# A change to a kernel

A Trainium2 kernel in Tile for eight cores. Each change is traced through the code before it is run; then its result is given, and at the end why.

## The reference

~~~python
import jax, jax.numpy as jnp
from jax import lax
import numpy as np
D_MODEL = 2048
BATCH = 1
SEQ = 512
DEPTH = 1
CHUNK = 64
D_MIX = D_MODEL
D_CONV = D_MIX // 2
CONV_GROUPS = 8
CONV_WIDTH = 3
D_GLA_V = D_MIX - D_CONV
GLA_HEADS = 4
GLA_DV = D_GLA_V // GLA_HEADS
GLA_DK = GLA_DV // 2
D_GLA_K = GLA_HEADS * GLA_DK
GATE_RANK = 16
GATE_NORMALIZER = 16.0
D_FF = 4 * D_MODEL
EPS = 1e-6
IN_SIZES = (D_CONV, D_CONV, D_CONV, D_GLA_K, D_GLA_K, D_GLA_V, D_GLA_V, GATE_RANK)
D_IN = sum(IN_SIZES)
kernel_name = "hymba_conv_gla_sqrelu_block"
def rmsnorm(x, g):
    xf = x.astype(jnp.float32)
    y = xf * lax.rsqrt(jnp.mean(xf * xf, axis=-1, keepdims=True) + EPS)
    return (y * g.astype(jnp.float32)).astype(x.dtype)
def group_rms(x, groups):
    xf = x.astype(jnp.float32).reshape(x.shape[:-1] + (groups, x.shape[-1] // groups))
    xf = xf * lax.rsqrt(jnp.mean(xf * xf, axis=-1, keepdims=True) + EPS)
    return xf.reshape(x.shape)
def short_conv_mixer(b_gate, c_gate, h, conv_w, conv_g):
    seq = h.shape[1]
    u = c_gate * h
    up = jnp.pad(u, ((0, 0), (CONV_WIDTH - 1, 0), (0, 0)))
    conv = sum(up[:, k:k + seq, :] * conv_w[:, k] for k in range(CONV_WIDTH))
    y = b_gate * conv
    return (group_rms(y, CONV_GROUPS) * conv_g.astype(jnp.float32)).astype(h.dtype)
def gla_chunk_causal(q, k, v, log_a):
    bsz, seq, nh, dk = q.shape
    dv = v.shape[-1]
    nc = seq // CHUNK
    f32 = jnp.float32
    q = q.astype(f32).reshape(bsz, nc, CHUNK, nh, dk) * (dk ** -0.5)
    k = k.astype(f32).reshape(bsz, nc, CHUNK, nh, dk)
    v = v.astype(f32).reshape(bsz, nc, CHUNK, nh, dv)
    la = log_a.astype(f32).reshape(bsz, nc, CHUNK, nh, dk)
    b_cum = jnp.cumsum(la, axis=2)
    b_end = b_cum[:, :, -1:]
    k_dec = k * jnp.exp(b_end - b_cum)
    kv = jnp.einsum('bnshk,bnshv->bnhkv', k_dec, v)
    decay = jnp.exp(b_end[:, :, 0])
    def step(state, xs):
        q_c, dec_c, kv_c = xs
        state = dec_c[..., None] * state + kv_c
        o_c = jnp.einsum('bthk,bhkv->bthv', q_c, state)
        return state, o_c
    s0 = jnp.zeros((bsz, nh, dk, dv), f32)
    xs = (jnp.moveaxis(q, 1, 0), jnp.moveaxis(decay, 1, 0), jnp.moveaxis(kv, 1, 0))
    _, o = lax.scan(step, s0, xs)
    return jnp.moveaxis(o, 0, 1).reshape(bsz, seq, nh, dv)
def setup_float32(seed: int = 0) -> dict:
    key = jax.random.key(0)
    ks = jax.random.split(key, 14)
    f32 = jnp.float32
    nrm = lambda k, shape, s: jax.random.normal(k, shape, f32) * s
    gain = lambda k, shape: 1.0 + 0.02 * jax.random.normal(k, shape, f32)
    return {
        "x": jax.random.normal(ks[0], (BATCH, SEQ, D_MODEL), f32),
        "norm1_g": gain(ks[1], (DEPTH, D_MODEL)),
        "w_in": nrm(ks[2], (DEPTH, D_MODEL, D_IN), D_MODEL ** -0.5),
        "w_gate_up": nrm(ks[3], (DEPTH, GATE_RANK, D_GLA_K), GATE_RANK ** -0.5),
        "b_gate": nrm(ks[4], (DEPTH, D_GLA_K), 0.1),
        "conv_w": nrm(ks[5], (DEPTH, D_CONV, CONV_WIDTH), CONV_WIDTH ** -0.5),
        "conv_norm_g": gain(ks[6], (DEPTH, D_CONV)),
        "gla_norm_g": gain(ks[7], (DEPTH, GLA_DV)),
        "w_out": nrm(ks[8], (DEPTH, D_MIX, D_MODEL), D_MIX ** -0.5),
        "norm2_g": gain(ks[9], (DEPTH, D_MODEL)),
        "w_ff1": nrm(ks[10], (DEPTH, D_MODEL, D_FF), D_MODEL ** -0.5),
        "w_ff2": nrm(ks[11], (DEPTH, D_FF, D_MODEL), D_FF ** -0.5),
        "norm_f_g": gain(ks[12], (D_MODEL,)),
    }
def reference_float32(x, norm1_g, w_in, w_gate_up, b_gate, conv_w, conv_norm_g, gla_norm_g,
              w_out, norm2_g, w_ff1, w_ff2, norm_f_g):
    bsz, seq, _ = x.shape
    split_at = [int(i) for i in np.cumsum(IN_SIZES)[:-1]]
    for l in range(DEPTH):
        u = rmsnorm(x, norm1_g[l])
        z = u @ w_in[l]
        cb, cc, ch, q, k, v, og, a_low = jnp.split(z, split_at, axis=-1)
        y_conv = short_conv_mixer(cb, cc, ch, conv_w[l], conv_norm_g[l])
        log_a = jax.nn.log_sigmoid(a_low @ w_gate_up[l] + b_gate[l]) / GATE_NORMALIZER
        o = gla_chunk_causal(q.reshape(bsz, seq, GLA_HEADS, GLA_DK),
                             k.reshape(bsz, seq, GLA_HEADS, GLA_DK),
                             v.reshape(bsz, seq, GLA_HEADS, GLA_DV),
                             log_a.reshape(bsz, seq, GLA_HEADS, GLA_DK))
        o = o * lax.rsqrt(jnp.mean(o * o, axis=-1, keepdims=True) + EPS)
        o = o * gla_norm_g[l].astype(jnp.float32) * jax.nn.silu(
            og.astype(jnp.float32).reshape(bsz, seq, GLA_HEADS, GLA_DV))
        y_gla = o.reshape(bsz, seq, D_GLA_V).astype(x.dtype)
        y = jnp.concatenate([y_conv, y_gla], axis=-1)
        x = x + y @ w_out[l]
        h = rmsnorm(x, norm2_g[l])
        x = x + jnp.square(jax.nn.relu(h @ w_ff1[l])) @ w_ff2[l]
    return rmsnorm(x, norm_f_g)
_drawn_inputs = setup_float32
def setup_float32(seed=0):
    import zlib
    import numpy as np
    out = dict(_drawn_inputs(seed))
    spreads = {}
    factors = {'b_gate': 3.608,
     'conv_norm_g': 4.672,
     'gla_norm_g': 7.89,
     'norm2_g': 3.511,
     'norm_f_g': 2.913}
    for name, (base, spread) in spreads.items():
        noise = np.random.default_rng([zlib.crc32(name.encode()), seed]).standard_normal(out[name].shape)
        drawn = base * np.exp(spread * noise) if base else spread * noise
        out[name] = __import__('jax').numpy.asarray(drawn.astype(out[name].dtype))
    for name, factor in factors.items():
        out[name] = (out[name] * factor).astype(out[name].dtype)
    return out
def setup_inputs():
    return {k: jnp.asarray(v).astype(jnp.bfloat16) for k, v in setup_float32(0).items()}
def reference(**inputs):
    out = reference_float32(**{k: v.astype(jnp.float32) for k, v in inputs.items()})
    return jax.tree.map(lambda v: v.astype(jnp.bfloat16), out)
~~~

## The kernel

This version passes the check below. Parts that the changes do not touch are left out, as marked.

~~~python
# ... lines 1 to 4 stand in the diff
C4 = ("core_b", "hbm")
BF = mybir.dt.bfloat16
F32 = mybir.dt.float32
ACT = mybir.ActivationFunctionType
OP = mybir.AluOpType
EPS = 1e-6
def input_shard_spec():
    return {
        "w_gate_up": (None, None, C4),
        "b_gate": (None, C4),
# ... lines 15 to 22 left out
def kernel(tc, ins, outs):
# ... lines 24 to 27 left out
    w_in = ins["w_in"][0].rearrange("(k p) n -> p k n", p=128)
    with tc.sbuf_pool(name="sb", bufs=1) as sb, tc.sbuf_pool(name="wk", bufs=2) as wk, tc.tile_pool(
        name="ps", bufs=1, space=bass.MemoryType.PSUM
    ) as pp:
        def bank(tag, bufs, dt=F32, n=512):
            return pp.tile([128, n], dt, name=tag, tag=tag, bufs=bufs)
        nc.scalar.preload_act_table_set("natural_log_exp_and_others")
        def share(tag, shape, name, dt=BF):
            return sb.tile(shape, dt, name=name, tag=tag)
        xs2 = share("x_0", [128, 2, 2048], "x0")
        xs = [xs2[:, i, :] for i in range(2)]
        x_b = sb.tile([128, 512], BF, name="x_b")
        w_qk = share("w2_0", [128, 2, 16, 128], "w_qk")
        w_v = share("w2_1", [128, 16, 256], "w_v")
        w_og = share("w2_2", [128, 16, 256], "w_og")
        w_a = sb.tile([128, 16, 32], BF, name="w_a")
        vec1 = sb.tile([16, 128], BF, name="vec1")
# ... lines 45 to 59 stand in the diff
        wz = sb.tile([128, 256], BF, name="wz")
        nc.vector.memset(wz[:], 0.0)
        nc.vector.memset(identz[:], 0.0)
        def fill_where_zero(t, pattern, base, cm, fill, n):
            g.affine_select(
                out=t, in_=t, pattern=pattern, base=base, channel_multiplier=cm, compare_op=OP.not_equal, fill=fill
            )
        fill_where_zero(ident[:], [[-1, 128]], 0, 1, 1.0, 128)
        col16 = sb.tile([128, 1], F32, name="col16")
# ... lines 69 to 71 left out
        def ldx(i, eng):
            for c in range(2):
                eng.dma_start(
                    out=xs[i][:, c * 1024 : c * 1024 + 1024], in_=x[i * 128 : (i + 1) * 128, c * 1024 : c * 1024 + 1024]
                )
        ldx(1, nc.scalar)
        nc.vector.memset(wg[:], 0.0)
        nc.vector.memset(w_a[:], 0.0)
        with tc.manual_schedule(engines={mybir.EngineType.SP}):
# ... lines 81 to 102 stand in the diff
        def ldb(out, in_):
            d = nc.sync.dma_start(out=out, in_=in_)
            if len(bulk) >= 3:
                after(d, bulk[-3])
            bulk.append(d)
# ... lines 108 to 126 left out
        def load_w2(f, gate=None):
            w2[f] = share(f"w2_{f}", [128, 2, 8, 256], f"w2_{f}")
            for j in range(2):
                for r in (0, 4):
                    d = ldb(w2[f][:, j, r : r + 4], w2_v[f, j, :, r : r + 4])
                    if gate and j + r == 0:
# ... lines 133 to 145 stand in the diff
        nc.vector.memset(ones_f[:], 1.0)
        nc.vector.memset(tri[:], 1.0 / 16)
        g.affine_select(
            out=tri[:], in_=tri[:], pattern=[[-1, 128]], base=0, channel_multiplier=1, compare_op=OP.is_gt, fill=0.0
        )
        g.memset(tri[64:128, 0:64], 0.0)
        nc.vector.memset(blk[:], 0.0)
# ... lines 153 to 160 stand in the diff
                out=bsum[:],
                in_=bsum[:],
                pattern=[[4 * sgn, 32], [0, 4]],
                base=base,
# ... lines 165 to 168 left out
        for j in range(1, 4):
            nc.gpsimd.tensor_copy(out=wg[32 * j : 32 * j + 16, :], in_=wg[0:16, :])
        cols = sb.tile([128, 22], F32, name="cols")
        cw = sb.tile([128, 2, 3], F32, name="cw")
        wps = bank("sm", 4)
# ... lines 174 to 186 stand in the diff
                replica_groups=groups, shared_outs=[dst], sems=1, stream=f"s{next(seq)}"
            ) as cc:
                (recv,) = cc.sems
                inc = cc.remote_dma_broadcast_einops(dst, src, remote_sem=recv, repeat=pattern)
                cc.wait_inc(recv, inc, acquire=[dst])
# ... lines 192 to 196 left out
        def half_b0():
            junk = wk.tile([128, 512], BF, name="junkb", tag="sq")
            ss = wk.tile([128, 1], F32, name="ssq")
            nc.scalar.activation(junk[:], x_b[:], ACT.Square, accum_out=ss[:])
            return ss
        def half_b1(ss):
# ... lines 203 to 248 stand in the diff
            for t in range(2):
                nc.tensor.matmul(ps[:, t * 128 : t * 128 + 128], ones_f[:], dgs[t][:], start=True, stop=True)
            nc.scalar.copy(Rb[:], ps)
        def tr_mm(i, tag):
            pss = []
# ... lines 254 to 262 left out
        def tr_ev(i, pss, kq, act=False):
# ... lines 264 to 278 left out
        def colblock(h, w, mid=None, at=8):
            ps = bank("mm", 4)[:, 0:256]
            for k in range(16):
                if k == at and mid:
# ... lines 283 to 293 stand in the diff
            return pss
        def evac(h, dst, ps, act):
            if h == 0:
                nc.vector.tensor_tensor(out=dst, in0=ps, in1=Rb[:], op=OP.mult)
            elif act:
                nc.scalar.copy(dst, ps)
            else:
                nc.vector.tensor_copy(out=dst, in_=ps)
        def t256(name):
            return wk.tile([128, 256], F32, name=name, tag="t256", bufs=12)
        def t512(name):
            return wk.tile([128, 2, 256], F32, name=name, tag="t512", bufs=2)
        def two(ap):
            return ap.rearrange("p (m t) -> p m t", m=2)
        wv2 = [w_v[:, :, 0:128], w_v[:, :, 128:256]]
        wo2 = [w_og[:, :, 0:128], w_og[:, :, 128:256]]
        qk_s = [sb.tile([128, 2, 256], BF, name=f"qk_s{h}") for h in range(2)]
        v_s = [sb.tile([128, 2, 256], BF, name=f"v_s{h}") for h in range(2)]
        ys = [sb.tile([128, 2, 512], BF, name=f"ys{h}") for h in range(2)]
        S = share("S_X1", [128, 8, 256], "S", F32)
        Sb = {}
        hi_v = pid_v // 4
        def do_v(h, m, mid=None, at=8):
            ps = colblock(h, wv2[m], mid, at)
            evac(h, v_s[h][:, m, :], ps, True)
        def do_qk(h, m, mid=None):
            ps = colblock(h, w_qk[:, m], mid)
# ... lines 321 to 326 stand in the diff
                    mm_u(
# ... lines 328 to 347 stand in the diff
            nc.scalar.activation(tmp[:], tmp[:], ACT.Ln, bias=1.0)
            st[h].update(la=la, G=G, tmp=tmp)
        def gla_la(h):
            la, G, tmp = (st[h][n] for n in ("la", "G", "tmp"))
            nc.vector.scalar_tensor_tensor(out=la[:], in0=G, scalar=0.0, in1=tmp[:], op0=OP.min, op1=OP.subtract)
        def gla_t(h):
            tp = bank("sm", 4, BF, 1024)
            for t in range(2):
                sl = slice(t * 128, t * 128 + 128)
                nc.tensor.transpose(tp[:, 384 * t : 384 * t + 128], qk_s[h][:, 1, sl], ident)
                for m in range(2):
                    nc.tensor.transpose(
                        tp[:, 384 * t + 128 * (m + 1) : 384 * t + 128 * (m + 2)], v_s[h][:, m, sl], ident
                    )
            tp3 = tp[:, 0:768].rearrange("p (t c) -> p t c", t=2)
            vt = wk.tile([128, 2, 256], BF, name="vt")
            nc.scalar.copy(vt[:], tp3[:, :, 128:384])
            st[h].update(vt=vt, tp3=tp3)
        def gla_d(h):
            la, tp3 = st[h]["la"], st[h]["tp3"]
            D = bank("sm", 4)
            nc.tensor.matmul(D[:, 0:256], tri[:], la[:], start=True, stop=True)
            for t in range(2):
                nc.tensor.matmul(
                    D[:, 256 + 2 * t : 258 + 2 * t], la[:, t * 128 : t * 128 + 128], blk[:], start=True, stop=True
                )
            ex = wk.tile([128, 260], F32, name="ex")
            nc.scalar.activation(ex[:], D[:, 0:260], ACT.Exp)
            kd = wk.tile([128, 2, 128], BF, name="kd")
            nc.vector.tensor_tensor(
                out=kd[:], in0=tp3[:, :, 0:128], in1=ex[:, 0:256].rearrange("p (t c) -> p t c", t=2), op=OP.mult
# ... lines 379 to 385 stand in the diff
                nc.tensor.matmul(
                    kvp[c % 2][:, c // 2 * 256 : c // 2 * 256 + 256],
                    kd[r0 : r0 + 64, c // 2, :],
                    vt[r0 : r0 + 64, c // 2, :],
# ... lines 390 to 395 stand in the diff
                src = kvp[c % 2][:, c // 2 * 256 : c // 2 * 256 + 256]
                if n == 0:
                    nc.vector.tensor_copy(out=S[:, 0, :], in_=src)
                else:
                    nc.vector.scalar_tensor_tensor(
# ... lines 401 to 403 left out
                        in1=src,
                        op0=OP.mult,
                        op1=OP.add,
                    )
                if c % 2:
# ... lines 409 to 422 stand in the diff
                    eng.tensor_tensor(
                        out=dst[:],
                        in0=U[:, m, o + j : o + j + 256],
                        in1=cw[:, m, j : j + 1].broadcast_to([128, 256]),
                        op=OP.mult,
# ... lines 428 to 443 left out
        def gla_o(h):
            op = bank("sm", 4)
            for c in range(4):
                for m in range(2):
                    nc.tensor.matmul(
                        op[:, m * 256 + c * 64 : m * 256 + c * 64 + 64],
                        st[h]["Sb"][:, c, m * 128 : m * 128 + 128],
                        qk_s[h][:, 0, c * 64 : c * 64 + 64],
                        start=True,
                        stop=True,
                    )
            sq = wk.tile([128, 2, 256], BF, name="osq", tag="sq")
            nc.scalar.activation(sq[:], two(op[:]), ACT.Square)
            st[h].update(op=op, osq=sq)
        def gla_n(h):
# ... lines 459 to 468 stand in the diff
                    in0=op[:, m * 256 : m * 256 + 256],
                    scalar=cols[:, 20 + m : 21 + m],
                    in1=ro[:],
                    op0=OP.mult,
                    op1=OP.mult,
                )
# ... lines 475 to 517 stand in the diff
        x1g = [sb.tile([128, 2, 256], BF, name=f"x1g{h}") for h in range(2)]
        x1r = [sb.tile([128, 2, 256], BF, name=f"x1r{h}") for h in range(2)]
        ss1 = [sb.tile([128, 2], F32, name=f"ss1_{h}") for h in range(2)]
# ... lines 521 to 554 stand in the diff
            xall[h] = share(f"gat{2 - 2 * h}", [128, 8, 2, 256], f"xall{h}")
            allgather(xall[h][:], x1g[h][:], "R p c f -> S p R c f")
        def resid(h):
            tp = bank("sm", 4, BF, 1024)
# ... lines 559 to 563 left out
            X = X1[:, 2 * h : 2 * h + 2, :]
            nc.vector.tensor_copy(out=X, in_=tp[:, 0:512].rearrange("p (t c) -> p t c", t=2))
            for t in range(2):
                junk = wk.tile([128, 256], BF, name="junk2", tag="csq")
                nc.scalar.activation(junk[:], X[:, t, :], ACT.Square, accum_out=ss1[h][:, t : t + 1])
            allgather(ss8[h][:], ss1[h][:], "R p c -> S p R c")
        def resid_b(h):
# ... lines 571 to 573 left out
            nc.vector.tensor_scalar(
                out=r2[h][:], in0=r2[h][:], scalar1=1.0 / 2048, scalar2=EPS, op0=OP.mult, op1=OP.add
            )
            nc.vector.reciprocal(out=r2[h][:], in_=r2[h][:])
# ... lines 578 to 589 stand in the diff
                        w1[fp][:, k, j * 128 : j * 128 + 128],
                        xall[h][:, k // 2, k % 2, :],
                        start=k == 0,
                        stop=k == 15,
                    )
# ... lines 595 to 601 stand in the diff
        ftags = ["gat1", "gat2", "gat0", "gat1"]
        def p4(i, cs=slice(0, 256)):
            h, t = i // 2, i % 2
            ps = bank("mm", 4)[:, cs]
            for fp in range(4):
                for j in range(2):
                    for r in range(8):
                        nc.tensor.matmul(
                            ps,
                            aall[h][fp][:, r, j, t * 128 : t * 128 + 128],
                            w2[fp][:, j, r, cs],
                            start=fp + j + r == 0,
# ... lines 614 to 710 stand in the diff
            gla_la(1)
# ... lines 712 to 727 stand in the diff
            p3(0, 1)
            p2(1)
            e2(1)
            p3(0, 2)
# ... lines 732 to 735 left out
            p3(1, 1)
            p3(1, 2)
            p3(1, 3)
            resid_b(1)
            fa = {}
# ... lines 741 to 756 stand in the diff
~~~

## The check

Each version is built for the chip and then run in the instruction-level simulator with its race detector on. The run must end, and the outputs must be finite and agree with the reference within bounds. A version can fail by a data race, a semaphore race, a deadlock, NaN or inf, wrong values, a read of memory that it has not written, or a refusal by the build. The simulator fills memory that was never written with NaN and refuses most reads of bytes that still belong to an earlier tile. Tile gives a tile its slot at its first write; tiles of one tag take their slots in the order in which the code first writes them, while other ready work may be reordered; a deadlock over slots is found when the kernel is built.

## Change 1, to the kernel above

~~~diff
--- before.py
+++ after.py
@@ -1,4 +1,3 @@
-import math
 from concourse import mybir
 import concourse.bass as bass
 C8 = ("core_a", "core_b", "hbm")
@@ -45,15 +44,14 @@
         vec = sb.tile([6, 128], BF, name="vec")
         cw_b = sb.tile([128, 2, 3], BF, name="cw_b")
         wg = sb.tile([128, 128], BF, name="wg")
-        bg = sb.tile([1, 128], BF, name="bg")
         gf_b = sb.tile([128, 256], BF, name="gf_b")
         x_own = sb.tile([128, 4, 256], BF, name="x_own")
         w_o = share("w_o", [128, 16, 256], "w_o")
         w1 = [share(f"w1_{i}", [128, 16, 256], f"w1_{i}") for i in range(4)]
         w2 = {}
-        def ldw(dst, off, n):
-            for s in (0, 8):
-                nc.sync.dma_start(out=dst[:, s : s + 8, :], in_=w_in[:, s : s + 8, bass.ds(off, n)])
+        def ldw(dst, off, n, step=8):
+            for s in range(0, 16, step):
+                nc.sync.dma_start(out=dst[:, s : s + step, :], in_=w_in[:, s : s + step, bass.ds(off, n)])
         g = nc.gpsimd
         identz = sb.tile([128, 384], BF, name="identz")
         ident = identz[:, 128:256]
@@ -81,22 +79,21 @@
             ldx(0, nc.sync)
             pid = nc.sync.partition_id()
             hi = pid // 4
-            ldw(w_v, 4096 - hi * 3072 + (pid % 4) * 256, 256)
-            nc.sync.dma_start(out=w_a[:, :, 0:16], in_=w_in[:, :, 6144:6160])
-            ldw(w_qk[:, 1], 3584 - hi * 1408 + (pid % 4) * (hi * 128 + 128), 128)
-            nc.sync.dma_start(out=wg[0:16, :], in_=ins["w_gate_up"][0])
-            nc.sync.dma_start(out=bg[:], in_=ins["b_gate"][:, :])
-            nc.sync.dma_start(out=wg[16:17, :], in_=ins["b_gate"][:, :])
+            ldw(w_v, 4096 - hi * 3072 + (pid % 4) * 256, 256, 4)
             nc.sync.dma_start(
                 out=x_b[:], in_=x[bass.ds(pid * 32 + 256, 32), :].rearrange("t (j c) -> (t j) c", j=4)
             )
+            ldw(w_qk[:, 1], 3584 - hi * 1408 + (pid % 4) * (hi * 128 + 128), 128)
+            nc.sync.dma_start(out=w_a[:, :, 0:16], in_=w_in[:, :, 6144:6160])
+            nc.sync.dma_start(out=wg[0:16, :], in_=ins["w_gate_up"][0])
+            nc.sync.dma_start(out=wg[16:17, :], in_=ins["b_gate"][:, :])
+            ldw(w_og, 5120 - hi * 5120 + (pid % 4) * 256, 256)
         pid_v = nc.vector.partition_id()
         ldw(w_qk[:, 0], 3072 - hi * 1024 + (pid % 4) * (hi * 128 + 128), 128)
         nc.sync.dma_start(out=vec[0:2, :], in_=ins["norm2_g"][0].rearrange("(k p) -> k p", p=128))
         nc.sync.dma_start(out=vec[2:4, :], in_=ins["conv_norm_g"][0].rearrange("(k p) -> k p", p=128))
         nc.sync.dma_start(out=vec[4:6, :], in_=ins["gla_norm_g"][0].rearrange("(k p) -> k p", p=128))
         nc.sync.dma_start(out=cw_b[:], in_=ins["conv_w"][0].rearrange("(m p) k -> p m k", p=128))
-        ldw(w_og, 5120 - hi * 5120 + (pid % 4) * 256, 256)
         nc.sync.dma_start(out=gf_b[:], in_=ins["norm_f_g"][:].unsqueeze(0).broadcast_to([128, 256]))
         wo_v = ins["w_out"][0].rearrange("(k p) n -> p k n", p=128)
         bulk = []
@@ -133,13 +130,13 @@
                         after(d, gate)
         load_w2(3)
         ones_m = sb.tile([128, 128], BF, name="ones_m")
-        tri = sb.tile([128, 128], F32, name="tri")
-        blk = sb.tile([128, 2], F32, name="blk")
+        tri = sb.tile([128, 128], BF, name="tri")
+        blk = sb.tile([128, 2], BF, name="blk")
         bsum = sb.tile([128, 128], F32, name="bsum")
         epst = sb.tile([128, 1], F32, name="epst")
         U = sb.tile([128, 2, 514], F32, name="U")
-        lns = sb.tile([128, 1], F32, name="lns")
-        ones_b = sb.tile([1, 128], BF, name="ones_b")
+        ones_h = sb.tile([128, 128], BF, name="ones_h")
+        eps2 = sb.tile([128, 1], F32, name="eps2")
         nc.vector.memset(epst[:], EPS)
         nc.vector.memset(ones_m[:], 1.0 / 128)
         ones_f = sb.tile([128, 128], BF, name="ones_f")
@@ -153,8 +150,8 @@
         nc.vector.memset(blk[0:64, 0:1], 1.0 / 16)
         nc.vector.memset(blk[64:128, 1:2], 1.0 / 16)
         nc.vector.memset(U[:, :, 0:2], 0.0)
-        nc.vector.memset(lns[:], -0.5 * math.log(128.0))
-        nc.vector.memset(ones_b[:], 1.0)
+        nc.vector.memset(ones_h[:], 1.0 / 256)
+        nc.vector.memset(eps2[:], 128 * EPS)
         nc.vector.memset(bsum[:], 1.0 / 2048)
         for sgn, base in ((-1, 0), (1, 3)):
             g.affine_select(
@@ -174,13 +171,12 @@
         for _ in range(11):
             nc.tensor.matmul(wps[:, 0:256], wz[:, 0:128], wz[:], start=True, stop=True)
         g1c = cols[:, 0:16]
-        def rs(dst, src, scale, bias=0.0):
-            n = src.shape[0]
-            nc.scalar.activation(dst, src, ACT.Ln, bias=epst[0:n, :], scale=scale)
-            nc.scalar.activation(dst, dst, ACT.Exp, scale=-0.5, bias=bias)
+        def rs(dst, src, eps=epst, scale=1.0):
+            nc.scalar.activation(dst, src, ACT.Ln, bias=eps[:], scale=scale)
+            nc.scalar.activation(dst, dst, ACT.Exp, scale=-0.5)
         uT0 = share("uT_0", [128, 16, 256], "uT0")
-        uT1 = share("uT_1", [128, 8, 16, 32], "uT1")
-        u_b = sb.tile([128, 16, 32], BF, name="u_b")
+        uT1 = share("uT_1", [128, 8, 17, 32], "uT1")
+        u_b = sb.tile([128, 17, 32], BF, name="u_b")
         seq = iter(range(100))
         def allgather(dst, src, pattern):
             with tc.collective(
@@ -203,46 +199,56 @@
             q = bank("sm", 4)[:, 0:1]
             nc.tensor.matmul(q, bsum[:], ss[:], start=True, stop=True)
             r = wk.tile([128, 1], F32, name="rstd")
-            rs(r[:], q, 1.0)
-            dg = wk.tile([128, 128], BF, name="diag", bufs=4)
-            nc.scalar.activation(dg[:], ident[:], ACT.Identity, scale=r[:])
-            return dg
+            rs(r[:], q)
+            return diag(r)
         def half_b2(dg):
             ps = bank("sm", 4)
             for c in range(4):
                 nc.tensor.matmul(
                     ps[:, c * 128 : c * 128 + 128], x_b[:, c * 128 : c * 128 + 128], dg[:], start=True, stop=True
                 )
+            return ps
+        def half_b3(ps):
             nc.vector.tensor_tensor(
-                out=u_b[:].rearrange("p (j c) t -> p c j t", j=4),
+                out=u_b[:, 0:16, :].rearrange("p (j c) t -> p c j t", j=4),
                 in0=ps[:].rearrange("p (c t j) -> p c j t", c=4, j=4),
                 in1=g1c.rearrange("p (j c) -> p c j", j=4).unsqueeze(3).broadcast_to([128, 4, 4, 32]),
                 op=OP.mult,
             )
+        def half_b4():
+            aps = bank("sm", 4)[:, 0:32]
+            for k in range(4):
+                for j in range(4):
+                    nc.tensor.matmul(
+                        aps[32 * j : 32 * j + 32, :],
+                        w_a[:, 4 * j + k, :],
+                        u_b[:, 4 * j + k, :],
+                        start=k == 0,
+                        stop=k == 3,
+                    )
+            return aps
+        def half_b5(aps):
+            nc.vector.tensor_scalar(out=u_b[:, 16, :], in0=aps, scalar1=col16[:], scalar2=None, op0=OP.add)
             allgather(
                 uT1[:].rearrange("p r k t -> p r (k t)"), u_b[:].rearrange("p k t -> p (k t)"), "R p c -> S p R c"
             )
-        def stats_sq(i, n):
+        def sq_act(x, acc):
             junk = wk.tile([128, 2048], BF, name="junk", tag="junk", bufs=2)
-            ss = wk.tile([128, 2], F32, name="ss")
-            nc.scalar.activation(junk[:, 0:n], xs[i][:, 0:n], ACT.Square, accum_out=ss[:, 0:1])
+            nc.scalar.activation(junk[:, 0 : x.shape[1]], x, ACT.Square, accum_out=acc)
+        def sq_dve(x, acc):
+            junk = wk.tile([128, 2048], BF, name="junkv", tag="junk", bufs=2)
             nc.vector.scalar_tensor_tensor(
-                out=junk[:, n:],
-                in0=xs[i][:, n:],
-                scalar=1.0,
-                in1=xs[i][:, n:],
-                op0=OP.mult,
-                op1=OP.mult,
-                accum_out=ss[:, 1:2],
-            )
-            return ss
+                out=junk[:, 0 : x.shape[1]], in0=x, scalar=1.0, in1=x, op0=OP.mult, op1=OP.mult, accum_out=acc
+            )
+        def diag(r):
+            dg = wk.tile([128, 128], BF, name="diag", bufs=4)
+            nc.vector.tensor_scalar(out=dg[:], in0=ident, scalar1=r[:], scalar2=None, op0=OP.mult)
+            return dg
         def stats_r(ss):
             r = wk.tile([128, 1], F32, name="rstd")
-            nc.vector.tensor_reduce(out=r[:], in_=ss[:], axis=mybir.AxisListType.X, op=OP.add)
-            rs(r[:], r[:], 1.0 / 2048)
-            dg = wk.tile([128, 128], BF, name="diag", bufs=4)
-            nc.scalar.activation(dg[:], ident[:], ACT.Identity, scale=r[:])
-            return dg
+            nc.vector.tensor_tensor(out=r[:], in0=ss[:, 0:1], in1=ss[:, 1:2], op=OP.add)
+            rs(r[:], r[:], scale=1.0 / 2048)
+            return diag(r)
         Rb = sb.tile([128, 256], F32, name="Rb")
         def row_rb(dgs):
             ps = bank("sm", 4)[:, 0:256]
@@ -283,11 +289,11 @@
                     mid()
                 mm_u(ps, w[:, k, :], h, k, start=k == 0, stop=k == 15)
             return ps
-        def colblock2(h, ws, mids={}):
+        def colblock2(h, ws, mids={}, step=8):
             pss = [bank("mm", 4)[:, 0:256] for _ in ws]
-            for k0 in (0, 8):
+            for k0 in range(0, 16, step):
                 for i, w in enumerate(ws):
-                    for k in range(k0, k0 + 8):
+                    for k in range(k0, k0 + step):
                         if (k0, i, k - k0) in mids:
                             mids[(k0, i, k - k0)]()
                         mm_u(pss[i], w[:, k, :], h, k, start=k == 0, stop=k == 15)
@@ -321,6 +327,11 @@
             evac(h, qk_s[h][:, m, :], ps, m == 0)
         st = [{}, {}]
         def gla_a(h):
+            if h:
+                aT = wk.tile([128, 256], BF, name="aT")
+                nc.gpsimd.tensor_copy(out=aT[:].rearrange("p (r t) -> p r t", r=8), in_=uT1[:, :, 16, :])
+                st[h]["aT"] = [aT[:, t * 128 : t * 128 + 128] for t in range(2)]
+                return
             aps = bank("sm", 4)[:, 0:256]
             for j in range(4):
                 for k in range(4):
@@ -328,20 +339,15 @@
                         aps[32 * j : 32 * j + 32, :], w_a[:, 4 * j + k, :], h, 4 * j + k, start=k == 0, stop=k == 3
                     )
             aT = wk.tile([128, 256], BF, name="aT")
-            if h == 0:
-                evac(h, aT[:], aps, False)
-            else:
-                nc.vector.tensor_scalar(out=aT[:], in0=aps, scalar1=col16[:], scalar2=None, op0=OP.add)
-            st[h]["aT"] = aT
+            evac(h, aT[:], aps, False)
+            nc.vector.tensor_scalar(out=aT[:], in0=aT[:], scalar1=col16[:], scalar2=None, op0=OP.add)
+            st[h]["aT"] = [aT[:, t * 128 : t * 128 + 128] for t in range(2)]
         def gla_g(h):
             aT = st[h]["aT"]
             G = bank("sm", 4)[:, 0:256]
             for t in range(2):
-                gt = G[:, t * 128 : t * 128 + 128]
-                nc.tensor.matmul(gt, aT[:, t * 128 : t * 128 + 128], wg[:], start=True, stop=h == 1)
-                if h == 0:
-                    nc.tensor.matmul(gt, ones_b[:], bg[:], start=False, stop=True)
-            la = t256("la")
+                nc.tensor.matmul(G[:, t * 128 : t * 128 + 128], aT[t], wg[:], start=True, stop=True)
+            la = wk.tile([128, 256], BF, name="la")
             tmp = t256("tmp")
             nc.scalar.activation(tmp[:], G, ACT.Abs)
             nc.scalar.activation(tmp[:], tmp[:], ACT.Exp, scale=-1.0)
@@ -379,7 +385,7 @@
             )
             st[h].update(ex=ex, kd=kd)
         def gla_s(h):
-            kd, vt, ex = st[h]["kd"], st[h]["vt"], st[h]["ex"]
+            kd, vt = st[h]["kd"], st[h]["vt"]
             kvp = [bank("sm", 4), bank("sm", 4)]
             for c in range(4):
                 r0 = c % 2 * 64
@@ -390,6 +396,9 @@
                     start=True,
                     stop=True,
                 )
+            st[h]["kvp"] = kvp
+        def gla_s2(h):
+            ex, kvp = st[h]["ex"], st[h]["kvp"]
             Sb = wk.tile([128, 4, 256], BF, name=f"Sb{h}", tag="Sb")
             for c in range(4):
                 n = 4 * h + c
@@ -409,14 +418,15 @@
                     nc.scalar.copy(Sb[:, c - 1 : c + 1, :], S[:, n - 1 : n + 1, :])
             st[h]["Sb"] = Sb
         def do_conv(h, m):
-            eng = nc.vector if m else nc.gpsimd
+            pool = m == 1 - h
+            eng = nc.gpsimd if pool else nc.vector
             if h == 0 and m == 1:
                 nc.gpsimd.tensor_copy(out=cw[:], in_=cw_b[:])
             o = 256 * h
             eng.tensor_tensor(out=U[:, m, 2 + o : 258 + o], in0=qk_s[h][:, m, :], in1=v_s[h][:, m, :], op=OP.mult)
             cv = t256(f"cv{h}{m}")
             st[h][f"cv{m}"] = cv
-            if m == 0:
+            if pool:
                 tap = t256("tap")
                 for j in (2, 1, 0):
                     dst = cv if j == 2 else tap
@@ -459,10 +469,10 @@
             op, sq = st[h]["op"], st[h]["osq"]
             sp = bank("sm", 4)[:, 0:256]
             for m in range(2):
-                nc.tensor.matmul(sp, ones_m[:], sq[:, m, :], start=m == 0, stop=m == 1)
+                nc.tensor.matmul(sp, ones_h[:], sq[:, m, :], start=m == 0, stop=m == 1)
             ro = t256("ro")
-            rs(ro[:], sp, 0.5 / 128.0, bias=lns[:])
-            for m in range(2):
+            rs(ro[:], sp, eps2)
+            for m in (1, 0) if h == 0 else (0, 1):
                 oR = t256(f"oR{h}{m}")
                 nc.vector.scalar_tensor_tensor(
                     out=oR[:],
@@ -475,43 +485,41 @@
                 st[h][f"oR{m}"] = oR
         def og_mm(h, m, mid=None, at=8):
             st[h][f"ogps{m}"] = colblock(h, wo2[m], mid, at)
-        def og_p(h, m):
+        def og_e(h, m):
             ps = st[h][f"ogps{m}"]
             if h == 0:
                 og = wk.tile([128, 256], F32, name="ogs", bufs=2)
                 evac(h, og[:], ps, False)
                 ps = og[:]
-            cv = st[h][f"cv{m}"]
             m_ = t256("og_m")
             nc.vector.tensor_scalar(out=m_[:], in0=ps, scalar1=-80.0, scalar2=None, op0=OP.max)
+            nc.scalar.activation(m_[:], m_[:], ACT.Exp, scale=-1.0)
+            st[h][f"og{m}"] = ps, m_
+        def og_c(h, m):
+            ps, cv = st[h][f"og{m}"][0], st[h][f"cv{m}"]
             nc.vector.tensor_tensor(out=cv[:], in0=cv[:], in1=ps, op=OP.mult)
             sq = wk.tile([128, 256], BF, name="csq", tag="csq")
             nc.scalar.activation(sq[:], cv[:], ACT.Square)
-            nc.scalar.activation(m_[:], m_[:], ACT.Exp, scale=-1.0)
-            st[h][f"og{m}"] = ps, m_, sq
-        def og_ms(h, m):
-            ps, m_, sq = st[h][f"og{m}"]
-            cv, oR = st[h][f"cv{m}"], st[h][f"oR{m}"]
+            st[h][f"csq{m}"] = sq
+        def slot(h, m, i):
+            return ys[h][:, bass.ds(i, 1), m * 256 : m * 256 + 256].rearrange("p o t -> p (o t)")
+        def ms_c(h, m):
+            cv = st[h][f"cv{m}"]
             ms = bank("sm", 4)[:, 0:256]
-            nc.tensor.matmul(ms, ones_m[:], sq[:], start=True, stop=True)
+            nc.tensor.matmul(ms, ones_m[:], st[h][f"csq{m}"][:], start=True, stop=True)
             rc = t256("rc")
-            rs(rc[:], ms, 1.0)
-            nc.scalar.activation(m_[:], m_[:], ACT.Ln, bias=1.0)
-            nc.scalar.activation(m_[:], m_[:], ACT.Exp, scale=-1.0)
-            nc.vector.tensor_tensor(out=oR[:], in0=oR[:], in1=ps, op=OP.mult)
+            rs(rc[:], ms)
             nc.vector.scalar_tensor_tensor(
-                out=ys[h][:, bass.ds(1 - hi_v, 1), m * 256 : m * 256 + 256].rearrange("p o t -> p (o t)"),
-                in0=cv[:],
-                scalar=cols[:, 18 + m : 19 + m],
-                in1=rc[:],
-                op0=OP.mult,
-                op1=OP.mult,
-            )
+                out=slot(h, m, 1 - hi_v), in0=cv[:], scalar=cols[:, 18 + m : 19 + m], in1=rc[:], op0=OP.mult, op1=OP.mult
+            )
+        def ms_s(h, m):
+            ps, m_ = st[h][f"og{m}"]
+            nc.vector.tensor_scalar(out=m_[:], in0=m_[:], scalar1=1.0, scalar2=None, op0=OP.add)
+            nc.vector.reciprocal(out=m_[:], in_=m_[:])
+            nc.vector.tensor_tensor(out=m_[:], in0=ps, in1=m_[:], op=OP.mult)
+        def ms_g(h, m):
             nc.vector.tensor_tensor(
-                out=ys[h][:, bass.ds(hi_v, 1), m * 256 : m * 256 + 256].rearrange("p o t -> p (o t)"),
-                in0=oR[:],
-                in1=m_[:],
-                op=OP.mult,
+                out=slot(h, m, hi_v), in0=st[h][f"oR{m}"][:], in1=st[h][f"og{m}"][1][:], op=OP.mult
             )
         yall = {}
         xall = {}
@@ -521,34 +529,36 @@
         ss8 = [sb.tile([128, 8, 2], F32, name=f"ss8_{h}") for h in range(2)]
         r2 = [sb.tile([128, 2], F32, name=f"r2_{h}") for h in range(2)]
         X1 = share("S_X1", [128, 4, 256], "X1", F32)
-        def e1(h):
-            yall[h] = share(f"gat{h}", [128, 8, 2, 256], f"yall{h}")
-            allgather(yall[h][:].rearrange("p r c f -> p r (c f)"), ys[h][:, 0, :], "R p f -> S p R f")
-        def p2(h, mid=None):
-            pms = []
-            for m in range(2):
-                if m and mid:
-                    mid()
-                pm = bank("mm", 4)[:, 0:256]
-                pms.append(pm)
-                for c in range(2):
+        def e1(h, m):
+            if h not in yall:
+                yall[h] = share(f"gat{h}", [128, 2, 8, 256], f"yall{h}")
+            allgather(yall[h][:, m], ys[h][:, 0, m * 256 : m * 256 + 256], "R p f -> S p R f")
+        def p2(h, mids={}, cs=(0, 1)):
+            pms = [bank("mm", 4)[:, 0:256] for _ in range(2)]
+            for i, c in enumerate(cs):
+                for m in range(2):
+                    pm = pms[m]
+                    if (i, m) in mids:
+                        mids[i, m]()
                     for r in range(8):
                         nc.tensor.matmul(
                             pm,
                             w_o[:, (r + 4) % 8 * 2 + c, m * 128 : m * 128 + 128],
-                            yall[h][:, r, c, :],
-                            start=c + r == 0,
-                            stop=False,
+                            yall[h][:, c, r, :],
+                            start=i + r == 0,
+                            stop=i == 1 and r == 7,
                         )
-                for t in range(2):
-                    nc.tensor.matmul(
-                        pm,
-                        x_own[:, 2 * h + t, m * 128 : m * 128 + 128],
-                        identz[:, 128 - 128 * t : 384 - 128 * t],
-                        start=False,
-                        stop=t == 1,
-                    )
-                nc.scalar.activation(x1g[h][:, m, :], pm, ACT.Identity, scale=cols[:, 16 + m : 17 + m])
+                        if i == 0 and r == 0:
+                            for t in range(2):
+                                nc.tensor.matmul(
+                                    pm[:, t * 128 : t * 128 + 128],
+                                    x_own[:, 2 * h + t, m * 128 : m * 128 + 128],
+                                    ident,
+                                    start=False,
+                                    stop=False,
+                                )
+                    if i == 1:
+                        nc.scalar.activation(x1g[h][:, m, :], pm, ACT.Identity, scale=cols[:, 16 + m : 17 + m])
             for m in range(2):
                 nc.vector.tensor_copy(out=x1r[h][:, m, :], in_=pms[m])
         def e2(h):
@@ -578,12 +588,12 @@
         aT2 = [sb.tile([128, 8, 256], BF, name=f"aT2_{h}") for h in range(2)]
         aall = [[], []]
         atags = [["uT_0", "uT_1", "x_0", "w_o"], ["w1_0", "w1_1", "w1_2", "w1_3"]]
-        def p3(h, fp, mid=None):
+        def p3(h, fp, mid=None, at=(1, 0)):
             ps = bank("mm", 4)
             for j in range(2):
                 f = 2 * fp + j
                 for k in range(16):
-                    if mid and j == 1 and k == 0:
+                    if mid and (j, k) == at:
                         mid()
                     nc.tensor.matmul(
                         ps[:, j * 256 : j * 256 + 256],
@@ -595,7 +605,11 @@
             rl = t512("rl")
             nc.scalar.activation(rl[:], two(ps[:]), ACT.Relu)
             e = nc.vector.tensor_tensor(out=aT2[h][:, 2 * fp : 2 * fp + 2, :], in0=rl[:], in1=rl[:], op=OP.mult)
-            al = share(atags[h][fp], [128, 8, 2, 256], f"aall{h}{fp}")
+            if atags[h][fp] == "uT_1":
+                al = share("uT_1", [128, 8 * 17 * 32], f"aall{h}{fp}")[:, 0:4096]
+                al = al.rearrange("p (r j t) -> p r j t", r=8, j=2)
+            else:
+                al = share(atags[h][fp], [128, 8, 2, 256], f"aall{h}{fp}")
             aall[h].append(al)
             allgather(al[:], aT2[h][:, 2 * fp : 2 * fp + 2, :], "R p c f -> S p R c f")
             return e
@@ -614,97 +628,104 @@
                             stop=fp == 3 and j == 1 and r == 7,
                         )
             return ps
-        def p4_x2(i, ps, cs=slice(0, 256)):
+        def p4_x2(i, ps, cs=slice(0, 256), fall=None):
             h, t = i // 2, i % 2
             n = cs.stop - cs.start
             x2 = t256("x2")[:, cs]
             nc.vector.scalar_tensor_tensor(
                 out=x2, in0=ps, scalar=r2[h][:, t : t + 1], in1=X1[:, i, cs], op0=OP.mult, op1=OP.add
             )
-            ss = wk.tile([128, 1], F32, name="ss2")
             fin = wk.tile([128, n + 2], BF, name="fin", tag=f"fin{n}", bufs=2)
             junk = wk.tile([128, 256], BF, name="junk2", tag="csq")[:, cs]
-            nc.scalar.activation(junk, x2, ACT.Square, accum_out=ss[:])
+            nc.scalar.activation(
+                junk, x2, ACT.Square, scale=2048.0**-0.5, accum_out=fin[:, n : n + 2].bitcast(F32)
+            )
             nc.vector.tensor_tensor(out=fin[:, 0:n], in0=x2, in1=gf_b[:, cs], op=OP.mult)
-            nc.vector.tensor_copy(out=fin[:, n : n + 1], in_=ss[:])
-            nc.vector.tensor_tensor(out=fin[:, n + 1 : n + 2], in0=ss[:], in1=fin[:, n : n + 1], op=OP.subtract)
-            fall = share(ftags[i] if cs.start == 0 else "gat2", [128, 8, n + 2], f"fall{i}{cs.start}")
-            allgather(fall[:], fin[:], "R p c -> S p R c")
-            return fall
-        def p4_tot(fall):
-            n = fall.shape[2] - 2
+            allgather(fall, fin[:], "R p c -> S p R c")
+        def p4_out(i, fall):
+            n = fall.shape[3] - 2
             tot = wk.tile([128, 1], F32, name="tot")
+            rf = wk.tile([128, 1], F32, name="rf")
             nc.vector.tensor_reduce(
-                out=tot[:], in_=fall[:, :, n : n + 2], axis=mybir.AxisListType.XY, op=OP.add
-            )
-            return tot
-        def p4_out(i, falls, bias):
-            rf = wk.tile([128, 1], F32, name="rf")
-            nc.scalar.activation(rf[:], p4_tot(falls[-1])[:], ACT.Ln, bias=bias, scale=1.0 / 2048)
-            nc.scalar.activation(rf[:], rf[:], ACT.Exp, scale=-0.5)
+                out=tot[:], in_=fall[:, :, :, n : n + 2].bitcast(F32), axis=mybir.AxisListType.XYZ, op=OP.add
+            )
+            rs(rf[:], tot[:])
             fo = wk.tile([128, 8, 256], BF, name="fo", tag="junk", bufs=2)
-            parts = []
-            c0 = 0
-            for f in falls:
-                n = f.shape[2] - 2
-                parts.append((f, n, c0))
-                c0 += n
-            for f, n, c in parts:
-                nc.scalar.activation(fo[:, 6:8, c : c + n], f[:, 6:8, 0:n], ACT.Identity, scale=rf[:])
-            for a, b in ((0, 4), (4, 6)):
-                for f, n, c in parts:
-                    nc.vector.tensor_scalar(
-                        out=fo[:, a:b, c : c + n], in0=f[:, a:b, 0:n], scalar1=rf[:], scalar2=None, op0=OP.mult
-                    )
-            for c in range(2):
+            def io(a):
+                o = fo[:, a : a + 2, :].rearrange("p r (h c) -> p r h c", c=n)
+                return o, fall[:, :, a : a + 2, 0:n].rearrange("p h r c -> p r h c")
+            def store(a):
                 nc.sync.dma_start(
-                    out=out[0, i * 128 : i * 128 + 128, c * 1024 : c * 1024 + 1024],
-                    in_=fo[:, 4 * c : 4 * c + 4, :].rearrange("p r c -> p (r c)"),
+                    out=out[0, i * 128 : i * 128 + 128, a * 256 : a * 256 + 512],
+                    in_=fo[:, a : a + 2, :].rearrange("p r c -> p (r c)"),
                 )
+            o, f = io(4)
+            nc.scalar.activation(o, f, ACT.Identity, scale=rf[:])
+            for a in (0, 2, 6):
+                o, f = io(a)
+                nc.vector.tensor_scalar(out=o, in0=f, scalar1=rf[:], scalar2=None, op0=OP.mult)
+            for a in (0, 2, 4, 6):
+                store(a)
         order = {mybir.EngineType.PE, mybir.EngineType.Activation, mybir.EngineType.DVE}
         with tc.manual_schedule(engines=order):
             vps = bank("sm", 4, BF, 1024)
             nc.tensor.transpose(vps[:, 0:16], vec1[:], ident[0:16, 0:16])
             nc.vector.tensor_copy(out=cols[:, 0:16], in_=vps[:, 0:16])
+            ss = [wk.tile([128, 2], F32, name="ss") for _ in range(2)]
+            sq_act(xs[0][:, 0:1024], ss[0][:, 0:1])
             t0 = tr_mm(0, "mm")
             t1 = tr_mm(1, "sm")
             tr_ev(0, t0, 0)
             tr_ev(0, t0, 1, True)
             tr_ev(0, t0, 2)
             tr_ev(0, t0, 3)
-            q0 = stats_sq(0, 1536)
             tr_ev(1, t1, 1, True)
             tr_ev(1, t1, 0)
             tr_ev(1, t1, 2)
             tr_ev(1, t1, 3, True)
-            d0 = stats_r(q0)
-            q1 = stats_sq(1, 512)
-            dgs = [d0, stats_r(q1)]
-            pss = colblock2(0, wv2)
+            sq_dve(xs[0][:, 1024:], ss[0][:, 1:2])
+            sq_act(xs[1][:, 0:1280], ss[1][:, 0:1])
+            sq_dve(xs[1][:, 1280:], ss[1][:, 1:2])
+            dgs = [stats_r(ss[0]), stats_r(ss[1])]
+            pss = colblock2(0, wv2, step=4)
+            ssb = half_b0()
             row_rb(dgs)
+            dgb = half_b1(ssb)
+            bps = []
+            ps1 = colblock(0, w_qk[:, 1], lambda: bps.append(half_b2(dgb)))
             for m in range(2):
                 evac(0, v_s[0][:, m, :], pss[m], False)
-            ssb = half_b0()
+            half_b3(bps[0])
+            aps = half_b4()
+            evac(0, qk_s[0][:, 1, :], ps1, False)
+            half_b5(aps)
+            do_conv(0, 1)
             gla_a(0)
-            do_qk(0, 1, lambda: gla_g(0))
-            gla_la(0)
-            do_conv(0, 1)
-            dgb = half_b1(ssb)
-            do_qk(0, 0, lambda: (gla_t(0), gla_d(0)))
-            do_conv(0, 0)
-            half_b2(dgb)
+            gla_t(0)
             vps = bank("sm", 4, BF, 1024)
             nc.tensor.transpose(vps[:, 0:6], vec[:], ident[0:6, 0:6])
             nc.vector.tensor_copy(out=cols[:, 16:22], in_=vps[:, 0:6])
-            pss = colblock2(0, [wo2[1], wo2[0]], {(0, 1, 0): lambda: gla_s(0), (8, 1, 4): lambda: gla_o(0)})
+            gla_g(0)
+            gla_la(0)
+            pss = colblock2(0, [wo2[1], wo2[0]], {(8, 0, 0): lambda: gla_d(0), (8, 1, 0): lambda: gla_s(0)})
             st[0].update(ogps1=pss[0], ogps0=pss[1])
-            og_p(0, 1)
-            og_p(0, 0)
-            do_v(1, 0, lambda: (gla_n(0), og_ms(0, 1)), 6)
+            og_e(0, 1)
+            og_c(0, 1)
+            gla_s2(0)
+            og_e(0, 0)
+            ms_s(0, 1)
+            do_qk(0, 0, lambda: ms_c(0, 1))
+            ms_s(0, 0)
+            do_conv(0, 0)
+            og_c(0, 0)
+            do_v(1, 0, lambda: gla_o(0), 8)
+            do_v(1, 1, lambda: (gla_n(0), ms_c(0, 0)), 6)
             gla_a(1)
-            do_v(1, 1, lambda: og_ms(0, 0), 2)
+            ms_g(0, 1)
+            ms_g(0, 0)
         with tc.manual_schedule(engines={mybir.EngineType.PE}):
-            e1(0)
+            e1(0, 1)
+            e1(0, 0)
             do_qk(1, 1)
             gla_g(1)
             do_conv(1, 1)
@@ -712,16 +733,23 @@
             do_qk(1, 0, lambda: gla_t(1))
             do_conv(1, 0)
             gla_d(1)
-            p2(0, lambda: gla_s(1))
+            p2(0, {(1, 0): lambda: (gla_s(1), gla_s2(1))}, (1, 0))
             e2(0)
             og_mm(1, 0, lambda: gla_o(1))
-            og_p(1, 0)
+            og_e(1, 0)
+            og_c(1, 0)
             gla_n(1)
+            ms_s(1, 0)
+            ms_g(1, 0)
             og_mm(1, 1)
-            og_ms(1, 0)
-            og_p(1, 1)
-            gate = p3(0, 0, lambda: og_ms(1, 1))
-            e1(1)
+            ms_c(1, 0)
+            e1(1, 0)
+            og_e(1, 1)
+            og_c(1, 1)
+            ms_s(1, 1)
+            ms_g(1, 1)
+            gate = p3(0, 0, lambda: ms_c(1, 1), (1, 4))
+            e1(1, 1)
             resid(0)
             load_w2(0, gate)
             load_w2(1)
@@ -741,16 +769,14 @@
             for i in range(3):
                 ps = p4(i)
                 if i:
-                    p4_out(i - 1, [fa[i - 1]], epst[:])
-                fa[i] = p4_x2(i, ps)
+                    p4_out(i - 1, fa[i - 1][:])
+                fa[i] = share(ftags[i], [128, 1, 8, 258], f"fall{i}")
+                p4_x2(i, ps, fall=fa[i][:, 0])
             lo, hi_ = slice(0, 128), slice(128, 256)
+            fa[3] = share(ftags[3], [128, 2, 8, 130], "fall3")
             ps = p4(3, lo)
-            p4_out(2, [fa[2]], epst[:])
-            f0 = p4_x2(3, ps, lo)
+            p4_out(2, fa[2][:])
+            p4_x2(3, ps, lo, fa[3][:, 0])
             ps = p4(3, hi_)
-            b = wk.tile([128, 1], F32, name="tot_b")
-            nc.vector.tensor_scalar(
-                out=b[:], in0=p4_tot(f0)[:], scalar1=1.0 / 2048, scalar2=EPS, op0=OP.mult, op1=OP.add
-            )
-            f1 = p4_x2(3, ps, hi_)
-            p4_out(3, [f0, f1], b[:])
+            p4_x2(3, ps, hi_, fa[3][:, 1])
+            p4_out(3, fa[3][:])
~~~

### Trace

1. Hunks in order.
- `import math`, `bg`, `lns`, `ones_b` go; `ones_h` and `eps2` come; `tri`, `blk` become BF.
- `ldw` gets `step`; SP loads are reordered, with `w_og` moved forward.
- `rs` takes an eps tile. `uT1` becomes `[128, 8, 17, 32]`, `u_b` `[128, 17, 32]`.
- half_b is split into b0 to b5, with the gate projection for the second half added as row 16.
- Statistics are split into `sq_act`, `sq_dve`, `diag`.
- `gla_a`, `gla_g` take the bias through row 16; `la` is BF; `gla_s` is split.
- `do_conv` swaps engines by `h`; `gla_n`, og and ms parts are rewritten.
- `e1` gathers per `m`; `p2` reorders its loop; `p3` gains `at`.
- The `uT_1` reuse is reshaped. `p4` packs an fp32 sum into `fin`; `fall` is 4-D.
- The two schedules are reordered.

2. Are removed names still read? The printed `rs` no longer takes `bias`; `gla_n` passes `eps2`, and `p4_out` and `ms_c` use the default `epst`. `ones_b` and `bg` were read only in the old `gla_g`, and `lns` only in the old `gla_n`. No printed reader remains.

3. Loads: `ldw(w_v, ..., 4)` runs s = 0, 4, 8, 12, which covers all 16. `w_og` keeps s = 0, 8. `hi` and `pid` are defined before the moved call, and `x_b` is loaded once.

4. Gate bias. Does `aT.T @ wg` still give `a_low @ w_gate_up + b_gate`? `wg` is zeroed, rows 0:16 are loaded, row 16 is `b_gate`, and the copies fill 32j..32j+15 only, so the bias appears once. `w_a` columns 16..31 stay zero, so `aps` row 16 is zero and `col16` must supply the one. Its fill is left out, but the old h = 1 path used that same add with the same `wg` row. For h = 0, `evac` scales by `Rb` first and `col16` is added after, so the bias is not scaled.

5. `half_b4`: for j = 0, k = 0..3 writes partitions 0..31; j = 3 writes 96..127. `start=k == 0` clears only the written quadrant, as the Trainium skill's PSUM page measures, so the four groups do not clear each other. All 128 rows and 32 columns are written before `half_b5` reads them into `u_b[:, 16, :]`. `half_b3` fills slices 0..15, so the gather sends no unwritten byte. Received `uT1[:, r, 16, t]` is token 32r + t, and `gla_a(1)` views `aT` as `(r t)`. The copy is SBUF to SBUF on GpSimd, which is legal.

6. `mm_u` is left out. Does the 17th slice shift its reads? It was already written for the layout `[p, r, k, t]` and indexes k below 16; its exact line cannot be checked. The later tile on `uT_1` has 8·17·32 = 4352 elements, sliced to 4096 = 8·2·256, so the size matches the tag.

7. BF `la` and `tri`: 1/16 is exact in bf16, both matmul operands are now bf16, and sums stay fp32 in PSUM. Rounding of `la` is about 2^-9 relative per term, and the cumulated exponent over 64 terms changes little.

8. `gla_n` algebra. Before: (128·(mean/128 + EPS))^-0.5 through the `lns` bias. Now `ones_h` = 1/256 over two m gives the mean over 256, and `eps2` = 128·EPS gives (mean + 128·EPS)^-0.5. Equal.

9. SiLU: `m_` = exp(-max(x, -80)), at most about 5.5e34; plus one, reciprocal, times x. Finite. For h = 1, `ps` is PSUM and `m_` is SBUF, so one PSUM input per instruction.

10. First manual section: can PE, ScalarE and VectorE wait in a circle? VectorE runs both `diag`s before the evacuations. `half_b1` puts its matmul after `row_rb`, and the mid at k = 8 needs `dgb`, whose `diag` precedes the `v_s` evacuation on VectorE. `half_b4` needs `half_b3`, which needs the mid; all are earlier. `gla_d(0)` at (8,0,0) needs `gla_la(0)`, earlier on VectorE; `gla_s(0)` at (8,1,0) needs `kd`, which precedes `og_e(0, 1)`. `ms_c(0, 1)` needs `csq1`, issued on ScalarE in `og_c(0, 1)`, whose `cv` comes from GpSimd's `do_conv(0, 1)` on `qk_s[0][:, 1]` and `v_s`, already evacuated. `gla_o(0)` needs `Sb` from `gla_s2(0)` and q from `do_qk(0, 0)`, both before. No circle.

11. "sm" slots, four: around `gla_d` the line is tp, vps, G, D, then two `kvp`. vps ends at its copy and G at `gla_la`, both before the `kd` operation, so both `kvp` find slots while tp and D live. `ms_c(0, 1)` follows `gla_s2`. "mm": the `colblock2` banks are released by `og_e`, which copies `ogs` for h = 0, before `do_qk(0, 0)` needs more than the remaining slots. Later, og10 and og11 hold two while `p3` takes others.

12. "t256" with 12: section one writes cv, tap, tmp, two og_m, rc, cv, ro, two oR, rc, about eleven; section two holds about eight at once. "junk" with 2 alternates with releases in issue order. `ss` has two, `rstd` two, with the third behind `diag` of the first.

13. `do_conv`: `cw` is copied at (0,1), the first call. With pool at m == 1 - h, `U[:, m]` is written by GpSimd in one half and VectorE in the other; the halo read at o + j = 256, 257 crosses engines, but it is the same tile `U`, so the dependency is tracked. The non-pool tail is left out.

14. `e1` and `ys`: m = 1 is gathered after `ms_c(0, 1)` and `ms_g(0, 1)`; (1,0) after `ms_c(1, 0)`; (1,1) after the `p3` mid. Dynamic slots `1 - hi_v` and `hi_v` fill both rows before each gather.

15. `p2`: cs = (1, 0): i = 0, r = 0 starts each of two separate banks, then `x_own` against `ident` adds into columns t·128 with `start=False`; bits there are set by the full 256-column start. Last: i = 1, r = 7 stops. `yall[h][:, c, r, :]` agrees with the gather; the `w_o` index is unchanged. `x1g` reads after stop.

16. `p4`: `fin[:, n : n + 2].bitcast(F32)` sits at byte 512 or 256, 4-byte aligned; row pitches 516 and 260 divide by 4. Square with scale 2048^-0.5 makes the sum a share of the mean, so `rs` with scale 1 fits. For `fall3`, XYZ sums 2·8 values; both halves are gathered first. `io(a)`: column r·256 + h·128 + c, right; a = 0, 2, 4, 6 are all computed and stored.

17. `fall3` on `gat1` follows `fall0`, whose last read `p4_out(0, ...)` is issued at i = 1. Two gathers land in disjoint halves of one tile; each has its own `sems=1` and `acquire=[dst]`. The same holds for `yall`.

18. No fault is met. The riskiest new access is the fp32 view in `fin` and `fall`, closed by the even n and even pitches 258 and 130. Next is the two-part gather into one tile, closed by separate receive semaphores. The forecast is a pass, with the left-out `mm_u` and conv tail the remaining doubt.

Verdict before the run: it passes the check (chance of passing: 83 in 100).

### Result

The version produced NaN or inf.

~~~text
concourse.bass_interp.WorkerFailure: Worker process crashed during simulation: 3 (exit code 1), 5 (exit code 1)
Worker 3 raised bass_rust.NonfiniteError: fin_1413 has 1 nan elements, 0.0030281007751937986%
(The other workers' errors are in this exception's `raised`, and on stderr.)
~~~

## Trying a fix

Workers 3 and 5 crashed; the printed error is worker 3's. 0.0030281% is 1/33024, and 33024 is 128·258, so `fin_1413` is a 258-column `fin` from one of the first three `p4_x2` calls. The changed `accum_out=fin[:, n : n + 2].bitcast(F32)` stores a finite fp32 sum across two elements of a BF tile. The low 16 bits of a sum are arbitrary; when bits 7 to 14 are all ones and the mantissa below is nonzero, that half is a bf16 NaN, about one value in 256, with 128 rows per tile. Step 16 checked only alignment. The bf16 gather needs finite payload elements. An fp32 `ss` split into a bf16 head and remainder supplies them at the same width; the reader in `p4_out` must sum both parts without `bitcast`.

~~~diff
--- before.py
+++ after.py
@@ -636,10 +636,11 @@
                 out=x2, in0=ps, scalar=r2[h][:, t : t + 1], in1=X1[:, i, cs], op0=OP.mult, op1=OP.add
             )
+            ss = wk.tile([128, 1], F32, name="ss2", tag="ssq")
             fin = wk.tile([128, n + 2], BF, name="fin", tag=f"fin{n}", bufs=2)
             junk = wk.tile([128, 256], BF, name="junk2", tag="csq")[:, cs]
-            nc.scalar.activation(
-                junk, x2, ACT.Square, scale=2048.0**-0.5, accum_out=fin[:, n : n + 2].bitcast(F32)
-            )
+            nc.scalar.activation(junk, x2, ACT.Square, scale=2048.0**-0.5, accum_out=ss[:])
             nc.vector.tensor_tensor(out=fin[:, 0:n], in0=x2, in1=gf_b[:, cs], op=OP.mult)
+            nc.vector.tensor_copy(out=fin[:, n : n + 1], in_=ss[:])
+            nc.vector.tensor_tensor(out=fin[:, n + 1 : n + 2], in0=ss[:], in1=fin[:, n : n + 1], op=OP.subtract)
             allgather(fall, fin[:], "R p c -> S p R c")
         def p4_out(i, fall):
@@ -648,5 +649,5 @@
             rf = wk.tile([128, 1], F32, name="rf")
             nc.vector.tensor_reduce(
-                out=tot[:], in_=fall[:, :, :, n : n + 2].bitcast(F32), axis=mybir.AxisListType.XYZ, op=OP.add
+                out=tot[:], in_=fall[:, :, :, n : n + 2], axis=mybir.AxisListType.XYZ, op=OP.add
             )
             rs(rf[:], tot[:])
~~~

Both trailing elements become finite bf16 numbers whose fp32 sum restores the partial mean to about 2^-17 relative. The final reduction adds 16 values per row for a full block and 32 for `fall3`; its pattern stays at three free dimensions. `ss` shares the tag `ssq`, so it adds little or no space. The split is the one the passing version used. The risk left is a second fault that the NaN stop hid, such as a race in the two-part gathers. Chance of passing: 88 in 100.

The patched version passed the check.

The run confirms that with two finite bf16 parts in place of the raw fp32 bits the check passes (not run on a chip). The patch removes the NaN pattern from `fin`, and both kinds of `fall` receive the finite parts. It only quiets the check: the reader in change 1 took the same pair of elements back as fp32, and no arithmetic used the low half as bf16. It gives up the change's direct fp32 sum and brings back two VectorE operations. "Step 16 checked only alignment" is false: step 16 also checked the scale and the count of summed values.

## Why change 1 failed

What decides the case is that the bytes were judged as bf16, the dtype under which `fin` is declared and gathered, even though `p4_out` views them as fp32. The messages state no such rule, and do not tell the declared dtype from the dtype of the gather's access; the element count agrees with it, and so does the passing run. The share of 1 in 33024 covers all 258 columns, so the check fired at the gather's read, not at the sum's write, which covers only the last two. At the stated odds, 128 partitions give about half a NaN expected per tile, so the fault depends on the data.

Before the change the removed lines stored the sum as a bf16 value plus a bf16 remainder, both finite.

On a chip only the checker objects, since a gather between equal dtypes copies the bytes and the reader takes the pair back as fp32 (not run).

The trace in hindsight. Step 16 went wrong, and step 18 repeated it. Step 16 quoted `fin[:, n : n + 2].bitcast(F32)` and passed it as aligned; step 18 named it the riskiest new access and closed it by "even n and even pitches 258 and 130". Those numbers are right, but they settle only whether the fp32 view is legal. It was assumed that bytes written as fp32 need no meaning under the tile's own dtype.

The printed code held the warning. `fin` is declared `BF`, and `allgather(fall, fin[:], ...)` passes all n + 2 columns under that dtype, with no bitcast. The removed `tensor_copy` of `ss` and subtract put two genuine bf16 values there, as the patched version does again. Splitting an fp32 number by hand into halves would have shown that the low one can be any pattern, NaN included. The algebra in steps 8 and 9 and the order of the gathers in step 17 hold.

To carry over. Where a change packs fp32 bits into a bf16 tile through a bitcast, and the tile is then gathered as bf16, check alignment and also what the low half reads as in bf16, because this simulator rejects a NaN pattern there even if no arithmetic uses it.
